# A change to a kernel

A Trainium2 kernel in raw Bass. Each change is traced through the code before it is run; then its result is given, and at the end why.

## The inputs

From the reference program:

~~~python
D_MODEL = 1024
BATCH = 1
SEQ = 1024
DEPTH = 1
MIX_WIDTH = D_MODEL
ATT_WIDTH = MIX_WIDTH // 2
SSD_WIDTH = MIX_WIDTH - ATT_WIDTH
DA_HEADS = 4
DA_HEAD_DIM = ATT_WIDTH // (2 * DA_HEADS)
DA_V_DIM = 2 * DA_HEAD_DIM
ROPE_THETA = 10000.0
Q_BLOCK = 128
SSD_HEAD_DIM = 64
SSD_HEADS = SSD_WIDTH // SSD_HEAD_DIM
SSD_GROUPS = 2
SSD_STATE = 128
SSD_CONV = 4
SSD_CHUNK = 128
PEER_HEADS = 8
PEER_NKEYS = 128
PEER_EXPERTS = PEER_NKEYS * PEER_NKEYS
PEER_TOPK = 16
PEER_DKEY = 256
PEER_TOKEN_BLOCK = 128
LN_EPS = 1e-5
RMS_EPS = 1e-5
QK_COLS = DA_HEADS * 2 * DA_HEAD_DIM
V_COLS = DA_HEADS * DA_V_DIM
SSD_BC = SSD_GROUPS * SSD_STATE
CONV_CH = SSD_WIDTH + 2 * SSD_BC
SPLIT_SIZES = [QK_COLS, QK_COLS, V_COLS, SSD_WIDTH, CONV_CH, SSD_HEADS]
IN_COLS = sum(SPLIT_SIZES)
kernel_name = 'hymba_diffattn_ssd_peer_deepnorm'
~~~

The reference program's inputs, by name, type and shape:

~~~text
x: float32 [1, 1024, 1024]
positions: int32 [1, 1024]
w_in: float32 [1, 1024, 3080]
w_out: float32 [1, 1024, 1024]
lambda_q1: float32 [1, 64]
lambda_k1: float32 [1, 64]
lambda_q2: float32 [1, 64]
lambda_k2: float32 [1, 64]
subln_g: float32 [1, 128]
conv_w: float32 [1, 4, 1024]
conv_b: float32 [1, 1024]
dt_bias: float32 [1, 8]
a_log: float32 [1, 8]
d_skip: float32 [1, 8]
ssd_norm_g: float32 [1, 512]
ln1_g: float32 [1, 1024]
ln1_b: float32 [1, 1024]
peer_wq: float32 [1, 1024, 2048]
peer_keys: float32 [1, 8, 2, 128, 128]
peer_u: float32 [1, 16384, 1024]
peer_v: float32 [1, 16384, 1024]
ln2_g: float32 [1, 1024]
ln2_b: float32 [1, 1024]
~~~

## The kernel

This version passes the check below. Parts that the changes do not touch are left out, as marked.

~~~python
import math
from contextlib import ExitStack
import numpy as np
import concourse.bass as bass
from concourse import mybir
F32 = mybir.dt.float32
U32 = mybir.dt.uint32
I32 = mybir.dt.int32
ALU = mybir.AluOpType
ACT = mybir.ActivationFunctionType
AX = mybir.AxisListType
P = 128
ATT = SSD = 512
DA_HEADS = 4
DA_DIM = 64
DA_V = 128
HALF = DA_DIM // 2
SSD_HEADS = 8
SSD_DIM = 64
CONV = 4
LAMBDA_INIT = 0.8 - 0.6 * math.exp(-0.3 * 0)
RMS_EPS = 1e-5
FAR = -1.0e30
INV_FREQ = np.float32(10000.0) ** (-np.arange(0, DA_DIM, 2, dtype=np.float32) / np.float32(DA_DIM))
TURN = 2 * math.pi
TURN_PARTS = (6.28125, 2029 * 2.0 ** -20, TURN - 6.28125 - 2029 * 2.0 ** -20)
PI_BELOW = 3.1415925
ROUND = 1.5 * 2.0 ** 23
D = 1024
T = 1024
NT = T // P
KC = D // P
HEADS = 8
NKEYS = 128
DKEY = 256
TOPK = 16
SLOTS = HEADS * TOPK
RING = 8
DIAGS = 8
LAG = 6
FIRST_HEADS = HEADS - LAG
FIRST_SLOTS = FIRST_HEADS * TOPK
U_FIRST_RING = 4
NORM_AT = 4
ALPHA = 2.0 ** 0.25
LN_EPS = 1e-5
NEG = -3.0e38
class Choice:
    def __init__(self, sb, tag):
        def buf(name, shape, dt=F32):
            return sb(name + tag, shape, dt)
        self.val = buf("val", [P, 2, TOPK])
        self.idx = buf("idx", [P, 2, TOPK], U32)
# ... lines 54 to 65 left out
def choose_experts(vec, dve, b, scores, ids, sc_done, sc_free, top_free, top_ready):
    dve.wait_ge(sc_done, 1).then_inc(sc_done, -1)
    for c in range(2):
        s = scores[:, c * NKEYS:(c + 1) * NKEYS]
        vec.max(b.val[:, c, 0:8], s)
    dve.drain()
    for c in range(2):
# ... lines 73 to 76 left out
    for c in range(2):
        vec.max(b.val[:, c, 8:16], b.work[:, c, :])
    dve.drain()
    for c in range(2):
        vec.max_index(b.idx[:, c, 8:16], b.val[:, c, 8:16], b.work[:, c, :])
    vec.tensor_tensor(b.cand[:], b.val[:, 0, :].unsqueeze(2).broadcast_to([P, TOPK, TOPK]),
                      b.val[:, 1, :].unsqueeze(1).broadcast_to([P, TOPK, TOPK]), ALU.add)
    dve.drain()
    vec.tensor_copy(b.idx_f[:], b.idx[:])
    dve.wait_ge(top_free, 1).then_inc(top_free, -1)
    flat = b.cand[:].rearrange("p a b -> p (a b)")
    rest = b.work[:].rearrange("p c n -> p (c n)")
    vec.max(b.top[:, 0:8], flat)
    dve.drain()
    vec.max_index(b.pos[:, 0:8], b.top[:, 0:8], flat)
    vec.match_replace(rest, b.top[:, 0:8], flat, NEG)
    dve.drain()
    vec.max(b.top[:, 8:16], rest)
    vec.tensor_scalar(b.neg_max[:], b.top[:, 0:1], -1.0, None, ALU.mult)
    dve.drain().then_inc(top_ready, 1)
# ... lines 97 to 103 left out
    full = [P, 2, TOPK, TOPK]
    vec.tensor_tensor(b.onehot[:], b.ab_f[:].unsqueeze(3).broadcast_to(full),
                      b.iota16[:].unsqueeze(1).unsqueeze(1).broadcast_to(full), ALU.is_equal)
    dve.drain()
    vec.tensor_tensor(b.onehot[:], b.onehot[:], b.idx_f[:].unsqueeze(2).broadcast_to(full), ALU.mult)
    dve.drain()
    vec.tensor_reduce(b.picked[:], b.onehot[:], AX.X, ALU.add)
    dve.drain()
    return vec.scalar_tensor_tensor(out=ids, in0=b.picked[:, 0, :],
                                    scalar=float(NKEYS), in1=b.picked[:, 1, :], op0=ALU.mult, op1=ALU.add)
def build_mixer(nc, x, x_t, positions, w_in, w_out, lambdas, subln_g, conv_w, conv_b, dt_bias, a_log,
                d_skip, ssd_norm_g, ln1_g, ln1_b, x1_dram, x1t_dram, peer_wq, keys_t, peer_u,
                ids_first, exp_first, coef_first, kept):
    vec, act_, mm = nc.vector, nc.scalar, nc.tensor
    with ExitStack() as ctx:
        def sb(name, shape, dt=F32, to=None):
            return (to or ctx).enter_context(nc.sbuf_tensor(name, shape, dt))
        def sem(name):
            return kept.enter_context(nc.semaphore(name))
        def handshake(name):
            return ctx.enter_context(nc.semaphore(name))
        bank = [ctx.enter_context(nc.psum_tensor(f"bank{i}", [P, 512], F32)) for i in range(4)]
        wide = [ctx.enter_context(nc.psum_tensor(f"wide{i}", [P, 1024], F32)) for i in range(2)]
# ... lines 127 to 145 left out
        xbc = sb("xbc", [P, KC, CONV - 1 + T], to=scan)
        dt_raw = sb("dt_raw", [P, NT * SSD_HEADS], to=scan)
        w_dt = sb("w_dt", [P, KC, SSD_HEADS], to=scan)
        cw = sb("cw", [P, KC, CONV], to=scan)
        cb = sb("cb", [P, KC], to=scan)
# ... lines 151 to 161 left out
        prod = sb("prod", [P, 2, ATT // 2], to=scan)
        per_head = [P, NT, SSD_HEADS]
        xs = sb("xs", [P, SSD], to=scan)
        bcs = sb("bcs", [P, 4 * P], to=scan)
        xd = sb("xd", [P, SSD], to=scan)
        xd_end = sb("xd_end", [P, SSD], to=scan)
        decay_in = sb("decay_in", [P, SSD_HEADS, P], to=scan)
        decays = sb("decays", [P, SSD_HEADS, P], to=scan)
        state = sb("state", [P, SSD], to=scan)
        ys = sb("ys", [P, SSD], to=scan)
        sq = sb("sq", [P, SSD], to=scan)
        ss = sb("ss", [P, 2], to=scan)
        rs = sb("rs", [P, 2], to=scan)
        norm_g = sb("norm_g", [P, SSD], to=scan)
        bias_dt = sb("bias_dt", [P, SSD_HEADS], to=scan)
        log_a = sb("log_a", [P, SSD_HEADS], to=scan)
        skip = sb("skip", [P, SSD_HEADS], to=scan)
        e_dt, u_dt, l_dt, dt, a, cs, ecs, dec, etot = (
            sb(n, per_head, to=scan) for n in ("e_dt", "u_dt", "l_dt", "dt", "a", "cs", "ecs", "dec", "etot"))
        chunk_in = [sem(f"chunk_in{i}") for i in range(KC)]
        w_landed = [sem(f"w_landed{i}") for i in range(2)]
        w_free = sem("w_free")
        dt_in = sem("dt_in")
        small_in = sem("small_in")
        act_group = sem("act_group")
        dve_group = sem("dve_group")
        bank_free = [sem(f"bank_free{i}") for i in range(2)]
        dt_by_heads = sem("dt_by_heads")
        dt_copied = sem("dt_copied")
        dt_done = sem("dt_done")
        xbc_ready = sem("xbc_ready")
        conv_ready = sem("conv_ready")
        conv_free = sem("conv_free")
        turns_ready = sem("turns_ready")
        trig_ready = sem("trig_ready")
        lam_ready = sem("lam_ready")
        lam_exped = sem("lam_exped")
        roped_ready = sem("roped_ready")
        roped_free = sem("roped_free")
        vecs_in = sem("vecs_in")
        prep = sem("prep")
        prep_pe = sem("prep_pe")
        exp_done = sem("exp_done")
        prep_act = sem("prep_act")
        cs_done = sem("cs_done")
        xt_done = sem("xt_done")
        xt_free = sem("xt_free")
        z_ready = sem("z_ready")
        state_for_pe = sem("state_for_pe")
        bc_done = sem("bc_done")
        bc_free = sem("bc_free")
        l_in_ready = sem("l_in_ready")
        l_in_free = sem("l_in_free")
        l_done = sem("l_done")
        l_free = sem("l_free")
# ... lines 217 to 219 left out
        decays_ready = sem("decays_ready")
        chunk_free = sem("chunk_free")
        xd_ready = sem("xd_ready")
        mixed_ready = sem("mixed_ready")
        st_done = sem("st_done")
        y_done = sem("y_done")
        y_banks_free = sem("y_banks_free")
        ss_ready = sem("ss_ready")
        rs_ready = sem("rs_ready")
        XT, BC, L, YO, ST, YD = bank[2], bank[3], bank[4], bank[5], bank[6], bank[7]
        flat = "p c h -> p (c h)"
        dt_t = decay_in[0:SSD_HEADS, :, :].rearrange("p h l -> p (h l)")
        def by_head(v):
            return v.unsqueeze(2).broadcast_to([P, SSD_HEADS, SSD_DIM])
        def heads(v):
            return v[:].rearrange("p (h d) -> p h d", d=SSD_DIM)
        blocks = [("xbc", 2048), ("xbc", 2560), ("z", 1536), ("v", 1024), ("k", 512), ("q", 0)]
        steps = 4 * NT
        def stage(step, lag):
            c, rest = divmod(step - 2 - lag, 3)
            return c if rest == 0 and 0 <= c < NT else None
        with nc.Block() as block:
            @block.sync
            def _(sp):
                def load(dst, n, c):
                    return sp.dma_start(dst, w_in[c * P:(c + 1) * P, blocks[n][1]:blocks[n][1] + 512])
# ... lines 246 to 259 left out
            def _(pool):
# ... lines 261 to 275 left out
                pool.wait_ge(step, 1).then_inc(step, -1)
                pool.wait_ge(prep, 1).then_inc(prep, -1)
                for c in range(NT):
                    pool.wait_ge(l_in_free, 1).then_inc(l_in_free, -1)
                    pool.tensor_tensor(decay_in[:], a[:, c, :].unsqueeze(2).broadcast_to([P, SSD_HEADS, P]),
                                       upper[:].unsqueeze(1).broadcast_to([P, SSD_HEADS, P]), ALU.mult).then_inc(l_in_ready, 1)
                    if c:
                        pool.wait_ge(ss_ready, 1).then_inc(ss_ready, -1)
# ... lines 284 to 287 left out
            def _(pe):
                pe.wait_ge(const_ready, 4)
                def channels(c, i):
                    return xbc[:, i, CONV - 1 + c * P:CONV - 1 + (c + 1) * P]
                def turn(n):
                    pe.wait_ge(roped_ready, 1).then_inc(roped_ready, -1)
                    pe.wait_ge(xt_free, 1).then_inc(xt_free, -1)
                    for h in range(DA_HEADS):
                        last = mm.transpose(XT[:, h * P:(h + 1) * P], roped[:, n % 2, h * P:(h + 1) * P], ident[:])
                    last.then_inc(xt_done, 1)
                def decay_half(i):
                    pe.wait_ge(l_free, 1).then_inc(l_free, -1)
                    mm.matmul(L[:], ones[:], decay_in[:, 4 * i:4 * i + 4, :].rearrange("p h l -> p (h l)"), start=True, stop=False)
                    mm.matmul(L[:], ident[:], mask_sl[:].rearrange("p h l -> p (h l)"), start=False, stop=True).then_inc(l_done, 1)
                def scan_stages(s):
                    if (c := stage(s, 3)) is not None:
                        pe.wait_ge(mixed_ready, 1).then_inc(mixed_ready, -1)
                        for h in range(SSD_HEADS):
                            last = mm.matmul(YD[:, h * SSD_DIM:(h + 1) * SSD_DIM], decays[:, h, :], xd[:, h * SSD_DIM:(h + 1) * SSD_DIM],
                                             start=True, stop=True)
                        last.then_inc(y_done, 1)
                    if (c := stage(s, 0)) is not None:
                        pe.wait_ge(xt_free, 1).then_inc(xt_free, -1)
                        for i in range(4):
                            last = mm.transpose(XT[:, i * P:(i + 1) * P], channels(c, i), ident[:])
                        last.then_inc(xt_done, 1)
                        pe.wait_ge(bc_free, 1).then_inc(bc_free, -1)
                        for g in range(2):
                            mm.transpose(BC[:, g * P:(g + 1) * P], channels(c, 4 + g), ident[:])
                        for g in range(2):
                            last = mm.matmul(BC[:, (2 + g) * P:(3 + g) * P], channels(c, 4 + g), channels(c, 6 + g), start=True, stop=True)
                        last.then_inc(bc_done, 1)
                        pe.wait_ge(l_in_ready, 1).then_inc(l_in_ready, -1)
                        decay_half(0)
                    if (c := stage(s, 1)) is not None:
                        decay_half(1)
                        pe.wait_ge(y_banks_free, 1).then_inc(y_banks_free, -1)
                        pe.wait_ge(state_for_pe, 1).then_inc(state_for_pe, -1)
                        for g in range(2):
                            mm.matmul(YO[:, g * 256:(g + 1) * 256], channels(c, 6 + g), state[:, g * 256:(g + 1) * 256], start=True, stop=True)
                    if (c := stage(s, 2)) is not None:
                        pe.wait_ge(xd_ready, 1).then_inc(xd_ready, -1)
                        pe.wait_ge(bcs_for_pe, 1).then_inc(bcs_for_pe, -1)
                        for g in range(2):
                            last = mm.matmul(ST[:, g * 256:(g + 1) * 256], bcs[:, g * P:(g + 1) * P], xd_end[:, g * 256:(g + 1) * 256],
                                             start=True, stop=True)
                        last.then_inc(st_done, 1)
                group = 0
                for n, (kind, _) in enumerate(blocks):
                    slot = n % 2
                    if n:
                        pe.wait_ge(w_landed[slot], 16).then_inc(w_landed[slot], -16)
                    for i in range(8):
                        s = group - 2 * NT
                        if n == 1 and i == 4:
                            pe.wait_ge(dt_copied, 1).then_inc(dt_copied, -1)
                            for t in range(NT):
                                last = mm.transpose(BC[:, t * SSD_HEADS:(t + 1) * SSD_HEADS], dt_t[:, t * P:(t + 1) * P],
                                                    ident[0:SSD_HEADS, 0:SSD_HEADS])
                            last.then_inc(dt_done, 1)
                        if s == 1:
                            pe.wait_ge(prep_pe, 1).then_inc(prep_pe, -1)
                            mm.matmul(YD[:, 0:64], upper[:], a[:].rearrange(flat), start=True, stop=True)
                            mm.matmul(YD[:, 64:128], ones[:], a[:].rearrange(flat), start=True, stop=True).then_inc(cs_done, 1)
                        scan_stages(s)
                        b = group % 2
                        pe.wait_ge(bank_free[b], 1).then_inc(bank_free[b], -1)
                        for c in range(KC):
                            if n == 0 and i == 0:
                                pe.wait_ge(chunk_in[c], 32)
                            if kind == "xbc":
                                lhs = w_ring[:, slot, c, (i // 2) * P:(i // 2 + 1) * P]
                                rhs = xt[:, c, (i % 2) * 512:(i % 2 + 1) * 512]
                            else:
                                lhs, rhs = xt[:, c, i * P:(i + 1) * P], w_ring[:, slot, c, :]
                            last = mm.matmul(bank[b][:], lhs, rhs, start=(c == 0), stop=(c == KC - 1))
                            if n and i == 0 and c == 0:
                                last.then_inc(w_free, 1)
                        last.then_inc(dve_group if kind in "kq" else act_group, 1)
                        group += 1
                        if kind in "kq" and (kind == "q" or i):
                            turn((kind == "q") * 8 + i - 1)
                    if n == 0:
                        pe.wait_ge(dt_in, 16).then_inc(dt_in, -16)
                        for half, out in enumerate((BC, L)):
                            for c in range(KC):
                                last = mm.matmul(out[0:SSD_HEADS, :], w_dt[:, c, :], xt[:, c, half * 512:(half + 1) * 512],
                                                 start=(c == 0), stop=(c == KC - 1))
                        last.then_inc(dt_by_heads, 1)
# ... lines 377 to 379 left out
            def _(act):
                act.dma_start(pos_i[:], positions).then_inc(small_in, 16)
                for i in range(4):
                    act.dma_start(lam_in[:, i, :], lambdas[i].partition_broadcast(P)).then_inc(small_in, 16)
                act.dma_start(cw[:], conv_w).then_inc(small_in, 16)
                act.dma_start(cb[:], conv_b).then_inc(small_in, 16)
                act.dma_start(w_dt[:], w_in[:, 3072:3072 + SSD_HEADS].rearrange("(c p) n -> p c n", p=P)).then_inc(dt_in, 16)
                for dst, src in ((bias_dt, dt_bias), (log_a, a_log), (skip, d_skip), (norm_g, ssd_norm_g)):
                    act.dma_start(dst[:], src.partition_broadcast(P)).then_inc(vecs_in, 16)
                for free in (*bank_free, xt_free, l_free):
                    act.sem_inc(free, 1)
                act.wait_ge(small_in, 16 * 7)
                act.wait_ge(vecs_in, 64)
                act.wait_ge(turns_ready, 1).then_inc(turns_ready, -1)
                act_.activation(trig[:], trig[:], ACT.Sin).then_inc(trig_ready, 1)
                act.wait_ge(lam_ready, 1).then_inc(lam_ready, -1)
                act_.activation(lam_exp[:], lam_dot[:], ACT.Exp).then_inc(lam_exped, 1)
                def smooth(ch):
                    act.wait_ge(conv_ready, 1).then_inc(conv_ready, -1)
                    act_.activation(xbc[:, ch, CONV - 1:], conv[:], ACT.Silu, bias=cb[:, ch:ch + 1])
                    act.drain().then_inc(conv_free, 1)
                def evacuate(dst, func, group):
                    act.wait_ge(act_group, 1).then_inc(act_group, -1)
                    act_.activation(dst, bank[group % 2][:], func).then_inc(bank_free[group % 2], 1)
                for ch in range(KC):
                    for half in range(2):
                        at = CONV - 1 + half * 512
                        evacuate(xbc[:, ch, at:at + 512], ACT.Copy, 2 * ch + half)
                    act.drain().then_inc(xbc_ready, 1)
                    if ch == KC // 2 - 1:
                        act.wait_ge(dt_by_heads, 1).then_inc(dt_by_heads, -1)
                        for half, src in enumerate((BC, L)):
                            act_.activation(dt_t[:, half * 512:(half + 1) * 512], src[0:SSD_HEADS, :], ACT.Copy)
                        act.drain().then_inc(dt_copied, 1)
                    if ch:
                        smooth(ch - 1)
                smooth(KC - 1)
                def keep_turned(n):
                    act.wait_ge(xt_done, 1).then_inc(xt_done, -1)
                    act.sem_inc(roped_free, 1)
                    dst = (k_t if n < NT else q_t)[:, :, (n % NT) * P:(n % NT + 1) * P]
                    act_.activation(dst, XT[:].rearrange("p (h n) -> p h n", h=DA_HEADS), ACT.Copy).then_inc(xt_free, 1)
                def dt_exponentials():
                    act.wait_ge(prep_act, 1).then_inc(prep_act, -1)
                    act_.activation(e_dt[:], e_dt[:], ACT.Exp)
                    act_.activation(log_a[:], log_a[:], ACT.Exp)
                    act.drain().then_inc(exp_done, 1)
                    act.wait_ge(prep_act, 1).then_inc(prep_act, -1)
                    act_.activation(l_dt[:], u_dt[:], ACT.Ln).then_inc(exp_done, 1)
                def decay_exponentials(c, i):
                    act.wait_ge(l_done, 1).then_inc(l_done, -1)
                    for h in range(4 * i, 4 * i + 4):
                        act_.activation(decays[:, h, :], L[:, (h % 4) * P:(h % 4 + 1) * P], ACT.Exp, bias=cs[:, c, h:h + 1])
                    act.drain().then_inc(l_free, 1)
                    act.sem_inc(decays_ready, 1)
                for s in range(steps):
                    if s == 0:
                        dt_exponentials()
                    if s == 1:
                        act.wait_ge(prep_act, 1).then_inc(prep_act, -1)
                        act_.activation(ecs[:], cs[:], ACT.Exp)
                        act_.activation(dec[:], dec[:], ACT.Exp)
                        act_.activation(etot[:], etot[:], ACT.Exp)
                        act.drain().then_inc(exp_done, 1)
                        act.wait_ge(prep_act, 1).then_inc(prep_act, -1)
                    if (c := stage(s, 0)) is not None:
                        act.wait_ge(xt_done, 1).then_inc(xt_done, -1)
                        act.wait_ge(chunk_free, 1).then_inc(chunk_free, -1)
                        act_.activation(xs[:], XT[:], ACT.Copy)
                        act.drain().then_inc(xt_free, 1)
                        act.sem_inc(xs_ready, 1)
                        act.wait_ge(bc_done, 1).then_inc(bc_done, -1)
                        act_.activation(bcs[:], BC[:], ACT.Copy)
                        act.drain().then_inc(bc_free, 1)
                        act.sem_inc(bcs_for_pe, 1)
                        decay_exponentials(c, 0)
                    if (c := stage(s, 1)) is not None:
                        decay_exponentials(c, 1)
                        act.sem_inc(l_in_free, 1)
                    if s < NT:
                        evacuate(z[:, s, :], ACT.Silu, s)
# ... lines 461 to 468 left out
            def _(dve):
# ... lines 470 to 479 left out
                full = [P, NT, HALF]
                vec.tensor_tensor(ang[:], pos_f[:].unsqueeze(2).broadcast_to(full), freq[:].unsqueeze(1).broadcast_to(full), ALU.mult)
                dve.drain()
                for i, quarter in enumerate((0.25, 0.0)):
                    t, n = trig[:, i], whole[:]
                    vec.tensor_scalar(n, ang[:], 1 / TURN, quarter, ALU.mult, ALU.add)
                    dve.drain()
                    vec.tensor_scalar(n, n, ROUND, None, ALU.add)
                    dve.drain()
                    vec.tensor_scalar(n, n, ROUND, None, ALU.subtract)
                    dve.drain()
                    vec.tensor_copy(t, ang[:])
                    for part in TURN_PARTS:
                        dve.drain()
                        vec.scalar_tensor_tensor(out=t, in0=n, scalar=-part, in1=t, op0=ALU.mult, op1=ALU.add)
                    dve.drain()
                    vec.tensor_scalar(t, t, quarter * TURN, PI_BELOW, ALU.add, ALU.min)
                    dve.drain()
                    vec.tensor_scalar(t, t, -PI_BELOW, None, ALU.max)
                dve.drain().then_inc(turns_ready, 1)
                dve.wait_ge(lam_exped, 1).then_inc(lam_exped, -1)
                vec.tensor_tensor(lam[:], lam_exp[:, 0:1], lam_exp[:, 1:2], ALU.subtract)
                dve.drain()
                vec.tensor_scalar(minus_lam[:], lam[:], LAMBDA_INIT, -1.0, ALU.add, ALU.mult)
                for ch in range(KC):
                    dve.wait_ge(xbc_ready, 1).then_inc(xbc_ready, -1)
                    dve.wait_ge(conv_free, 1).then_inc(conv_free, -1)
                    vec.tensor_scalar(conv[:], xbc[:, ch, 0:T], cw[:, ch, 0:1], None, ALU.mult)
                    for i in range(1, CONV):
                        dve.drain()
                        vec.scalar_tensor_tensor(out=conv[:], in0=xbc[:, ch, i:i + T], scalar=cw[:, ch, i:i + 1],
                                                 in1=conv[:], op0=ALU.mult, op1=ALU.add)
                    dve.drain().then_inc(conv_ready, 1)
                dve.wait_ge(dt_done, 1).then_inc(dt_done, -1)
                vec.tensor_copy(dt_raw[:], BC[:, 0:NT * SSD_HEADS])
                dve.drain().then_inc(bc_free, 1)
                dve.wait_ge(trig_ready, 1).then_inc(trig_ready, -1)
                dve.sem_inc(roped_free, 2)
                vec.memset(state[:], 0.0).then_inc(state_for_pe, 1)
                dve.sem_inc(l_in_free, 1)
                dve.sem_inc(chunk_free, 1)
                dve.sem_inc(y_banks_free, 1)
                dve.wait_ge(vecs_in, 64)
                raw = dt_raw[:].rearrange("p (c h) -> p c h", h=SSD_HEADS)
                vec.tensor_tensor(raw, raw, bias_dt[:].unsqueeze(1).broadcast_to(per_head), ALU.add)
                dve.drain()
                vec.tensor_scalar(u_dt[:], raw, -1.0, None, ALU.mult)
                dve.drain()
                vec.tensor_tensor(e_dt[:], raw, u_dt[:], ALU.min)
                dve.drain().then_inc(prep_act, 1)
                dve.wait_ge(exp_done, 1).then_inc(exp_done, -1)
                vec.tensor_scalar(u_dt[:], e_dt[:], 1.0, None, ALU.add)
                dve.drain().then_inc(prep_act, 1)
                vec.tensor_scalar(dt[:], u_dt[:], -1.0, None, ALU.add)
                dve.drain()
                vec.tensor_tensor(e_dt[:], e_dt[:], dt[:], ALU.subtract)
                dve.wait_ge(exp_done, 1).then_inc(exp_done, -1)
                vec.reciprocal(u_dt[:], u_dt[:])
                dve.drain()
                vec.tensor_tensor(e_dt[:], e_dt[:], u_dt[:], ALU.mult)
                vec.tensor_scalar(dt[:], raw, 0.0, None, ALU.max)
                dve.drain()
                vec.tensor_tensor(dt[:], dt[:], e_dt[:], ALU.add)
                dve.drain()
                vec.tensor_tensor(dt[:], dt[:], l_dt[:], ALU.add)
                vec.tensor_scalar(log_a[:], log_a[:], -1.0, None, ALU.mult)
                dve.drain()
                vec.tensor_tensor(a[:], dt[:], log_a[:].unsqueeze(1).broadcast_to(per_head), ALU.mult)
                dve.drain().then_inc(prep, 1)
                dve.sem_inc(prep_pe, 1)
                dve.wait_ge(cs_done, 1).then_inc(cs_done, -1)
                both = YD[:, 0:128].rearrange("p (k c h) -> p k c h", k=2, h=SSD_HEADS)
                vec.tensor_copy(cs[:], both[:, 0])
                vec.tensor_copy(etot[:], both[:, 1])
                dve.drain()
                vec.tensor_tensor(dec[:], etot[:], cs[:], ALU.subtract)
                dve.drain().then_inc(prep_act, 1)
                dve.wait_ge(exp_done, 1).then_inc(exp_done, -1)
                vec.tensor_scalar(cs[:], cs[:], -1.0, None, ALU.mult)
                dve.drain().then_inc(prep_act, 1)
                def rope(n):
                    t, b = n % NT, n % 2
                    dve.wait_ge(dve_group, 1).then_inc(dve_group, -1)
                    src = bank[b][:].rearrange("p (g two n) -> p g two n", two=2, n=HALF)
                    dst = roped[:, n % 2, :].rearrange("p (g two n) -> p g two n", two=2, n=HALF)
                    part = [P, 2 * DA_HEADS, HALF]
                    cos = trig[:, 0, t, :].unsqueeze(1).broadcast_to(part)
                    sin = trig[:, 1, t, :].unsqueeze(1).broadcast_to(part)
                    p0, p1 = (prod[:, i, :].rearrange("p (g n) -> p g n", n=HALF) for i in range(2))
                    dve.wait_ge(roped_free, 1).then_inc(roped_free, -1)
                    vec.tensor_tensor(p0, src[:, :, 1, :], sin, ALU.mult)
                    vec.tensor_tensor(p1, src[:, :, 0, :], sin, ALU.mult)
                    vec.tensor_tensor(dst[:, :, 0, :], src[:, :, 0, :], cos, ALU.mult)
                    vec.tensor_tensor(dst[:, :, 1, :], src[:, :, 1, :], cos, ALU.mult)
                    dve.drain().then_inc(bank_free[b], 1)
                    vec.tensor_tensor(dst[:, :, 0, :], dst[:, :, 0, :], p0, ALU.subtract)
                    vec.tensor_tensor(dst[:, :, 1, :], dst[:, :, 1, :], p1, ALU.add)
                    dve.drain().then_inc(roped_ready, 1)
                for s in range(steps):
                    if (c := stage(s, 3)) is not None:
# ... lines 580 to 583 left out
                        vec.tensor_tensor(ys[:], ys[:], YD[:], ALU.add)
                        dve.drain().then_inc(y_banks_free, 1)
                        dve.sem_inc(chunk_free, 1)
                        vec.tensor_tensor(ys[:], ys[:], sq[:], ALU.add)
                        dve.drain()
# ... lines 589 to 597 left out
                    if (c := stage(s, 0)) is not None:
                        dve.wait_ge(xs_ready, 1).then_inc(xs_ready, -1)
                        vec.tensor_tensor(heads(xd), heads(xs), by_head(dt[:, c, :]), ALU.mult)
                        dve.drain()
                        vec.tensor_tensor(heads(xd_end), heads(xd), by_head(dec[:, c, :]), ALU.mult)
                        dve.drain().then_inc(xd_ready, 1)
                    for g in range(2):
                        if (c := stage(s, 1 + g)) is not None:
                            dve.wait_ge(decays_ready, 1).then_inc(decays_ready, -1)
                            vec.tensor_tensor(decays[:, 4 * g:4 * g + 4, :], decays[:, 4 * g:4 * g + 4, :],
                                              bcs[:, (2 + g) * P:(3 + g) * P].unsqueeze(1).broadcast_to([P, 4, P]), ALU.mult)
                            if g:
                                dve.drain().then_inc(mixed_ready, 1)
                    if (c := stage(s, 2)) is not None:
                        dve.wait_ge(st_done, 1).then_inc(st_done, -1)
                        vec.tensor_tensor(heads(state), heads(state), by_head(etot[:, c, :]), ALU.mult)
                        dve.drain()
                        vec.tensor_tensor(state[:], state[:], ST[:], ALU.add)
                        dve.drain().then_inc(state_for_pe, 1)
                    if (c := stage(s, 4)) is not None:
                        dve.wait_ge(rs_ready, 1).then_inc(rs_ready, -1)
# ... lines 619 to 706 left out
        SC, TP, PV, OP = wide, bank[0:2], bank[2], bank[3]
        items = NT * DA_HEADS
        CHOICE = 15
        last_step = items - 1 + 12
        def choice(n, lag):
            g, rest = divmod(n - CHOICE - lag, DA_HEADS)
            return g if rest == 0 and 0 <= g < HEADS // 2 else None
        def products(n):
            def count(k):
                if k < CHOICE + 7:
                    return 0
                return (2, 2, 3, 4)[k % DA_HEADS]
            done = sum(count(k) for k in range(n))
            return range(min(done, FIRST_SLOTS), min(done + count(n), FIRST_SLOTS))
        def tail(n, lag):
            t, rest = divmod(n - lag, DA_HEADS)
            return t if rest == 0 and 0 <= t < NT else None
        with nc.Block() as block:
            @block.sync
# ... lines 726 to 728 left out
                def load_pair(g):
                    part = slice(g * 2 * DKEY, (g + 1) * 2 * DKEY)
                    sp.dma_start(wq_pair[:], peer_wq[:, part].rearrange("(c p) n -> p c n", p=P)).then_inc(wq_in, 16)
                    sp.dma_start(keys_pair[:], keys_t[:, part]).then_inc(wq_in, 16)
# ... lines 733 to 780 left out
            def _(pe):
                def scores(n):
                    t, h = divmod(n, DA_HEADS)
                    keys = (t + 1) * P
                    for c in range(2):
                        rows = slice(c * DA_DIM, (c + 1) * DA_DIM)
                        pe.wait_ge(sc_free[c], 1).then_inc(sc_free[c], -1)
                        for k0 in range(0, keys, 512):
                            k1 = min(keys, k0 + 512)
                            diagonal = k1 == keys
                            last = mm.matmul(SC[c][:, k0:k1], q_t[rows, h, t * P:(t + 1) * P], k_t[rows, h, k0:k1],
# ... lines 792 to 795 left out
                def turn(n):
                    t = n // DA_HEADS
                    pe.wait_ge(w_ready, 1).then_inc(w_ready, -1)
                    for h2 in range(t // 4 + 1):
                        pe.wait_ge(t_free[h2], 1).then_inc(t_free[h2], -1)
                        for k in range(4 * h2, min(4 * h2 + 4, t + 1)):
                            last = mm.transpose(TP[h2][:, (k % 4) * P:(k % 4 + 1) * P], probs0[:, n % 3, k * P:(k + 1) * P], ident[:])
                        last.then_inc(t_done[h2], 1)
                def weigh(n):
                    t, h = divmod(n, DA_HEADS)
                    if h == 0:
                        pe.wait_ge(pv_free, 1).then_inc(pv_free, -1)
                    pe.wait_ge(wt_ready, 1).then_inc(wt_ready, -1)
                    for k in range(t + 1):
                        last = mm.matmul(PV[:, h * P:(h + 1) * P], wt[:, n % 2, k, :], val[:, k, h * P:(h + 1) * P],
                                         start=(k == 0), stop=(k == t))
                    if h == DA_HEADS - 1:
                        last.then_inc(pv_done, 1)
                for n in range(last_step + 1):
# ... lines 815 to 846 left out
                    if (t := tail(n, 10)) is not None:
                        if t == 0:
                            pe.wait_ge(w_out_in, 32)
                        pe.wait_ge(mix_ready, 1).then_inc(mix_ready, -1)
                        for half in range(2):
                            if half == 0 and choice(n, 3) is not None:
                                pe.wait_ge(pair_for_pe, 1).then_inc(pair_for_pe, -1)
                            else:
                                pe.wait_ge(op_free, 1).then_inc(op_free, -1)
                            for c in range(KC):
                                last = mm.matmul(OP[:], mix_t[:, c, :], w_ring[:, half, c, :],
                                                 start=(c == 0), stop=(c == KC - 1))
                            last.then_inc(op_done, 1)
# ... lines 860 to 868 left out
            def _(act):
# ... lines 870 to 873 left out
                for n in range(last_step + 1):
                    if n < items:
                        keys = (n // DA_HEADS + 1) * P
                        for c in range(2):
                            act.wait_ge(mx_ready[c], 1).then_inc(mx_ready[c], -1)
                            act_.activation((probs0[:, n % 3] if c == 0 else probs1[:, n % 2])[:, 0:keys], SC[c][:, 0:keys], ACT.Exp, bias=mx[:, n % 2, c:c + 1],
                                            scale=DA_DIM ** -0.5, accum_out=rsum[:, n % 3, c:c + 1])
                            act.drain().then_inc(sc_free[c], 1)
                        act.sem_inc(probs_ready, 1)
                    for which in range(2):
                        if (g := choice(n, 6 + which)) is not None:
                            act.wait_ge(top_ready, 1).then_inc(top_ready, -1)
                            act_.activation(exp_first[:, (2 * g + which) * TOPK:(2 * g + which + 1) * TOPK], b.top[:], ACT.Exp,
                                            bias=b.neg_max[:, 0:1]).then_inc(top_free, 1)
                    if 2 <= n < items + 2:
                        m = n - 2
                        t = m // DA_HEADS
                        for h2 in range(t // 4 + 1):
                            k0, k1 = 4 * h2, min(4 * h2 + 4, t + 1)
                            act.wait_ge(t_done[h2], 1).then_inc(t_done[h2], -1)
                            act_.activation(wt[:, m % 2, k0:k1, :].rearrange("p k n -> p (k n)"), TP[h2][:, 0:(k1 - k0) * P], ACT.Copy)
                            act.drain().then_inc(t_free[h2], 1)
                        act.sem_inc(wt_ready, 1)
                    if tail(n, 6) is not None:
                        act.wait_ge(pv_done, 1).then_inc(pv_done, -1)
                        for h in range(DA_HEADS):
                            part = slice(h * DA_V, (h + 1) * DA_V)
                            act_.activation(att[:, part], PV[:, part], ACT.Copy, scale=rinv[:, tail(n, 6) % 2, h, 0:1])
                        act.drain().then_inc(pv_free, 1)
                        act.sem_inc(att_copied, 1)
# ... lines 904 to 921 left out
                    if choice(n, 0) is not None:
                        act.wait_ge(q_done, 1).then_inc(q_done, -1)
                        act_.activation(q_pair[:], OP[:], ACT.Copy).then_inc(q_copied, 1)
                    if choice(n, 1) is not None:
                        act.wait_ge(qt_done, 1).then_inc(qt_done, -1)
                        act_.activation(qt_pair[:], OP[:], ACT.Copy).then_inc(qt_copied, 1)
                    if choice(n, 2) is not None:
                        act.wait_ge(pair_scored, 1).then_inc(pair_scored, -1)
# ... lines 930 to 934 left out
                act.wait_ge(dots_ready, 1).then_inc(dots_ready, -1)
                act_.activation(dots_first[:], dots_first[:], ACT.Gelu).then_inc(gelu_ready, 1)
            @block.vector
            def _(dve):
# ... lines 939 to 1040 left out
def refine_rsqrt(nc, dve, out, var, std, tmp):
    vec = nc.vector
    vec.reciprocal(out, std)
    dve.drain()
    vec.tensor_tensor(tmp, out, out, ALU.mult)
    dve.drain()
    vec.tensor_tensor(tmp, tmp, var, ALU.mult)
    dve.drain()
    vec.tensor_scalar(tmp, tmp, -0.5, 1.5, ALU.mult, ALU.add)
    dve.drain()
    vec.tensor_tensor(out, out, tmp, ALU.mult)
    dve.drain()
def build_experts(nc, x1_dram, x1t_dram, ids_first, exp_first, coef_first, peer_wq, keys_t, peer_u, peer_v, ln2_g, ln2_b, out):
    with ExitStack() as ctx:
        def sb(name, shape, dt=F32):
            return ctx.enter_context(nc.sbuf_tensor(name, shape, dt))
        def ps(name, shape):
            return ctx.enter_context(nc.psum_tensor(name, shape, F32))
        def sem(name):
            return ctx.enter_context(nc.semaphore(name))
# ... lines 1061 to 1134 left out
        def rounds(eng, body):
            body(1, True, True, False)
            with eng.Fori(2, NT) as r:
                body(r, True, True, True)
            body(NT, False, True, True)
            body(NT + 1, False, False, True)
        def groups(r, eng, group, turn):
            for g in range(LAG):
                group(g, g % 2, True)
            turn()
            with eng.Fori(LAG // 2, HEADS // 2) as half:
                for par in range(2):
                    group(half * 2 + par, par, not (isinstance(r, int) and r == NT))
# ... lines 1148 to 1150 left out
            def round_(r, sel, v, ended):
                if sel:
                    sp.wait_ge(sel_free, 1).then_inc(sel_free, -1)
                    sp.dma_start(x1t_sel[:].rearrange("p c n -> p (c n)"),
                                 x1t_dram[bass.ds(r * P, P), :]).then_inc(sel_in, 16)
                if ended:
                    sp.wait_ge(y_ready, 1).then_inc(y_ready, -1)
                    sp.dma_start(out[bass.ds((r - 2) * P, P), :], y[:]).then_inc(y_free, 16)
                if sel:
                    sp.wait_ge(xu_free, 1).then_inc(xu_free, -1)
                    sp.dma_start(x1_u[:], x1_dram[bass.ds(r * P, P), :]).then_inc(xu_in, 16)
# ... lines 1162 to 1188 left out
            def gather(ring, slot, table, ids, par, j, landed):
                pool.indirect_dma_start(ring[:, slot, :], None, table,
                                        bass.IndirectOffsetOnAxis(ap=ids[:, par, j:j + 1], axis=0))\
                    .then_inc(landed[slot], 16)
# ... lines 1193 to 1230 left out
                def turn():
                    pass
                def group(g, par, u):
                    def add_rows(j0, j1):
                        for j in range(j0, j1):
                            slot = j % RING
                            pe.wait_ge(diag_ready, 1).then_inc(diag_ready, -1)
                            pe.wait_ge(v_landed[slot], (((r - 1) * HEADS + g) * (TOPK // RING) + j // RING + 1) * 16)
                            nc.tensor.matmul(acc[0][:], diag[:, j % DIAGS, :], v_ring[:, slot, 0:512],
                                             start=False, stop=False, skip_group_check=True)\
                                .then_inc(diag_free, 1)
                            nc.tensor.matmul(acc[1][:], diag[:, j % DIAGS, :], v_ring[:, slot, 512:1024],
                                             start=False, stop=False, skip_group_check=True)\
                                .then_inc(v_free, 1)
# ... lines 1245 to 1284 left out
                    def diagonals(j0, j1):
                        for j in range(j0, j1):
                            act.wait_ge(diag_free, 1).then_inc(diag_free, -1)
                            nc.scalar.activation(diag[:, j % DIAGS, :], ident[:], ACT.Copy,
                                                 scale=coef_v[:, par, j:j + 1]).then_inc(diag_ready, 1)
# ... lines 1290 to 1378 left out
                def turn():
                    dve.wait_ge(opened, 1).then_inc(opened, -1)
                    if sel:
                        dve.sem_inc(xu_free, 1)
                        dve.wait_ge(xu_in, 16).then_inc(xu_in, -16)
                        dve.sem_inc(xu_for_pe, 1)
# ... lines 1385 to 1389 left out
_INS = ['x', 'x_t', 'positions', 'w_in', 'w_out', 'lambda_q1', 'lambda_k1', 'lambda_q2', 'lambda_k2', 'subln_g', 'conv_w',
        'conv_b', 'dt_bias', 'a_log', 'd_skip', 'ssd_norm_g', 'ln1_g', 'ln1_b', 'peer_wq', 'peer_keys', 'peer_u', 'peer_v',
        'ln2_g', 'ln2_b']
def build(nc, x, x_t, positions, w_in, w_out, lambda_q1, lambda_k1, lambda_q2, lambda_k2, subln_g, conv_w, conv_b, dt_bias,
          a_log, d_skip, ssd_norm_g, ln1_g, ln1_b, peer_wq, peer_keys, peer_u, peer_v, ln2_g, ln2_b, out):
    x1_dram = nc.dram_tensor("x1_rows", (T, D), F32).ap()
    x1t_dram = nc.dram_tensor("x1_tiles_t", (T, D), F32).ap()
    with ExitStack() as kept:
        ids_first = kept.enter_context(nc.sbuf_tensor("ids_first", [P, SLOTS], U32))
        exp_first = kept.enter_context(nc.sbuf_tensor("exp_first", [P, SLOTS], F32))
        coef_first = kept.enter_context(nc.sbuf_tensor("coef_first", [P, FIRST_SLOTS], F32))
        build_mixer(nc, x, x_t, positions, w_in, w_out, (lambda_q1, lambda_k1, lambda_q2, lambda_k2), subln_g, conv_w, conv_b,
                    dt_bias, a_log, d_skip, ssd_norm_g, ln1_g, ln1_b, x1_dram, x1t_dram, peer_wq, peer_keys, peer_u,
                    ids_first, exp_first, coef_first, kept)
        build_experts(nc, x1_dram, x1t_dram, ids_first, exp_first, coef_first, peer_wq, peer_keys, peer_u, peer_v, ln2_g, ln2_b, out)
def kernel(**inputs):
# ... lines 1406 to 1415 left out
    for name in _INS:
        arrays[f"in_{name}_dram"] = np.ascontiguousarray(a[name])
        args.append(nc.dram_tensor(f"in_{name}_dram", a[name].shape, mybir.dt.from_np(a[name].dtype), kind="ExternalInput").ap())
    args.append(nc.dram_tensor("out_0_dram", (T, D), F32, kind="ExternalOutput").ap())
# ... lines 1420 to 1423 left out
~~~

## The check

Each version is built for the chip and then run in the instruction-level simulator with its race detector on. The run must end, and the outputs must be finite and agree with the reference within bounds. A version can fail by a data race, a semaphore race, a deadlock, NaN or inf, wrong values, a read of memory that it has not written, or a refusal by the build. The simulator fills memory that was never written with NaN and refuses most reads of bytes that still belong to an earlier tile.

## Change 1, to the kernel above

~~~diff
--- before.py
+++ after.py
@@ -186,6 +186,7 @@
         act_group = sem("act_group")
         dve_group = sem("dve_group")
         bank_free = [sem(f"bank_free{i}") for i in range(2)]
+        xbc_smooth = sem("xbc_smooth")
         dt_by_heads = sem("dt_by_heads")
         dt_copied = sem("dt_copied")
         dt_done = sem("dt_done")
@@ -349,6 +350,7 @@
                             pe.wait_ge(prep_pe, 1).then_inc(prep_pe, -1)
                             mm.matmul(YD[:, 0:64], upper[:], a[:].rearrange(flat), start=True, stop=True)
                             mm.matmul(YD[:, 64:128], ones[:], a[:].rearrange(flat), start=True, stop=True).then_inc(cs_done, 1)
+                            pe.wait_ge(xbc_smooth, 1)
                         scan_stages(s)
                         b = group % 2
                         pe.wait_ge(bank_free[b], 1).then_inc(bank_free[b], -1)
@@ -401,8 +403,17 @@
                 def evacuate(dst, func, group):
                     act.wait_ge(act_group, 1).then_inc(act_group, -1)
                     act_.activation(dst, bank[group % 2][:], func).then_inc(bank_free[group % 2], 1)
+                def dt_exponentials():
+                    act.wait_ge(prep_act, 1).then_inc(prep_act, -1)
+                    act_.activation(e_dt[:], e_dt[:], ACT.Exp)
+                    act_.activation(log_a[:], log_a[:], ACT.Exp)
+                    act.drain().then_inc(exp_done, 1)
+                    act.wait_ge(prep_act, 1).then_inc(prep_act, -1)
+                    act_.activation(l_dt[:], u_dt[:], ACT.Ln).then_inc(exp_done, 1)
                 for ch in range(KC):
                     for half in range(2):
+                        if ch == KC - 1 and half:
+                            dt_exponentials()
                         at = CONV - 1 + half * 512
                         evacuate(xbc[:, ch, at:at + 512], ACT.Copy, 2 * ch + half)
                     act.drain().then_inc(xbc_ready, 1)
@@ -414,18 +425,12 @@
                     if ch:
                         smooth(ch - 1)
                 smooth(KC - 1)
+                act.sem_inc(xbc_smooth, 1)
                 def keep_turned(n):
                     act.wait_ge(xt_done, 1).then_inc(xt_done, -1)
                     act.sem_inc(roped_free, 1)
                     dst = (k_t if n < NT else q_t)[:, :, (n % NT) * P:(n % NT + 1) * P]
                     act_.activation(dst, XT[:].rearrange("p (h n) -> p h n", h=DA_HEADS), ACT.Copy).then_inc(xt_free, 1)
-                def dt_exponentials():
-                    act.wait_ge(prep_act, 1).then_inc(prep_act, -1)
-                    act_.activation(e_dt[:], e_dt[:], ACT.Exp)
-                    act_.activation(log_a[:], log_a[:], ACT.Exp)
-                    act.drain().then_inc(exp_done, 1)
-                    act.wait_ge(prep_act, 1).then_inc(prep_act, -1)
-                    act_.activation(l_dt[:], u_dt[:], ACT.Ln).then_inc(exp_done, 1)
                 def decay_exponentials(c, i):
                     act.wait_ge(l_done, 1).then_inc(l_done, -1)
                     for h in range(4 * i, 4 * i + 4):
@@ -433,8 +438,6 @@
                     act.drain().then_inc(l_free, 1)
                     act.sem_inc(decays_ready, 1)
                 for s in range(steps):
-                    if s == 0:
-                        dt_exponentials()
                     if s == 1:
                         act.wait_ge(prep_act, 1).then_inc(prep_act, -1)
                         act_.activation(ecs[:], cs[:], ACT.Exp)
@@ -501,7 +504,47 @@
                 vec.tensor_tensor(lam[:], lam_exp[:, 0:1], lam_exp[:, 1:2], ALU.subtract)
                 dve.drain()
                 vec.tensor_scalar(minus_lam[:], lam[:], LAMBDA_INIT, -1.0, ALU.add, ALU.mult)
+                def prepare_steps():
+                    dve.wait_ge(dt_done, 1).then_inc(dt_done, -1)
+                    vec.tensor_copy(dt_raw[:], BC[:, 0:NT * SSD_HEADS])
+                    dve.drain().then_inc(bc_free, 1)
+                    dve.wait_ge(trig_ready, 1).then_inc(trig_ready, -1)
+                    dve.sem_inc(roped_free, 2)
+                    vec.memset(state[:], 0.0).then_inc(state_for_pe, 1)
+                    dve.sem_inc(l_in_free, 1)
+                    dve.sem_inc(chunk_free, 1)
+                    dve.sem_inc(y_banks_free, 1)
+                    dve.wait_ge(vecs_in, 64)
+                    raw = dt_raw[:].rearrange("p (c h) -> p c h", h=SSD_HEADS)
+                    vec.tensor_tensor(raw, raw, bias_dt[:].unsqueeze(1).broadcast_to(per_head), ALU.add)
+                    dve.drain()
+                    vec.tensor_scalar(u_dt[:], raw, -1.0, None, ALU.mult)
+                    dve.drain()
+                    vec.tensor_tensor(e_dt[:], raw, u_dt[:], ALU.min)
+                    dve.drain().then_inc(prep_act, 1)
+                    dve.wait_ge(exp_done, 1).then_inc(exp_done, -1)
+                    vec.tensor_scalar(u_dt[:], e_dt[:], 1.0, None, ALU.add)
+                    dve.drain().then_inc(prep_act, 1)
+                    vec.tensor_scalar(dt[:], u_dt[:], -1.0, None, ALU.add)
+                    dve.drain()
+                    vec.tensor_tensor(e_dt[:], e_dt[:], dt[:], ALU.subtract)
+                    dve.wait_ge(exp_done, 1).then_inc(exp_done, -1)
+                    vec.reciprocal(u_dt[:], u_dt[:])
+                    dve.drain()
+                    vec.tensor_tensor(e_dt[:], e_dt[:], u_dt[:], ALU.mult)
+                    vec.tensor_scalar(dt[:], raw, 0.0, None, ALU.max)
+                    dve.drain()
+                    vec.tensor_tensor(dt[:], dt[:], e_dt[:], ALU.add)
+                    dve.drain()
+                    vec.tensor_tensor(dt[:], dt[:], l_dt[:], ALU.add)
+                    vec.tensor_scalar(log_a[:], log_a[:], -1.0, None, ALU.mult)
+                    dve.drain()
+                    vec.tensor_tensor(a[:], dt[:], log_a[:].unsqueeze(1).broadcast_to(per_head), ALU.mult)
+                    dve.drain().then_inc(prep, 1)
+                    dve.sem_inc(prep_pe, 1)
                 for ch in range(KC):
+                    if ch == KC - 1:
+                        prepare_steps()
                     dve.wait_ge(xbc_ready, 1).then_inc(xbc_ready, -1)
                     dve.wait_ge(conv_free, 1).then_inc(conv_free, -1)
                     vec.tensor_scalar(conv[:], xbc[:, ch, 0:T], cw[:, ch, 0:1], None, ALU.mult)
@@ -510,43 +553,6 @@
                         vec.scalar_tensor_tensor(out=conv[:], in0=xbc[:, ch, i:i + T], scalar=cw[:, ch, i:i + 1],
                                                  in1=conv[:], op0=ALU.mult, op1=ALU.add)
                     dve.drain().then_inc(conv_ready, 1)
-                dve.wait_ge(dt_done, 1).then_inc(dt_done, -1)
-                vec.tensor_copy(dt_raw[:], BC[:, 0:NT * SSD_HEADS])
-                dve.drain().then_inc(bc_free, 1)
-                dve.wait_ge(trig_ready, 1).then_inc(trig_ready, -1)
-                dve.sem_inc(roped_free, 2)
-                vec.memset(state[:], 0.0).then_inc(state_for_pe, 1)
-                dve.sem_inc(l_in_free, 1)
-                dve.sem_inc(chunk_free, 1)
-                dve.sem_inc(y_banks_free, 1)
-                dve.wait_ge(vecs_in, 64)
-                raw = dt_raw[:].rearrange("p (c h) -> p c h", h=SSD_HEADS)
-                vec.tensor_tensor(raw, raw, bias_dt[:].unsqueeze(1).broadcast_to(per_head), ALU.add)
-                dve.drain()
-                vec.tensor_scalar(u_dt[:], raw, -1.0, None, ALU.mult)
-                dve.drain()
-                vec.tensor_tensor(e_dt[:], raw, u_dt[:], ALU.min)
-                dve.drain().then_inc(prep_act, 1)
-                dve.wait_ge(exp_done, 1).then_inc(exp_done, -1)
-                vec.tensor_scalar(u_dt[:], e_dt[:], 1.0, None, ALU.add)
-                dve.drain().then_inc(prep_act, 1)
-                vec.tensor_scalar(dt[:], u_dt[:], -1.0, None, ALU.add)
-                dve.drain()
-                vec.tensor_tensor(e_dt[:], e_dt[:], dt[:], ALU.subtract)
-                dve.wait_ge(exp_done, 1).then_inc(exp_done, -1)
-                vec.reciprocal(u_dt[:], u_dt[:])
-                dve.drain()
-                vec.tensor_tensor(e_dt[:], e_dt[:], u_dt[:], ALU.mult)
-                vec.tensor_scalar(dt[:], raw, 0.0, None, ALU.max)
-                dve.drain()
-                vec.tensor_tensor(dt[:], dt[:], e_dt[:], ALU.add)
-                dve.drain()
-                vec.tensor_tensor(dt[:], dt[:], l_dt[:], ALU.add)
-                vec.tensor_scalar(log_a[:], log_a[:], -1.0, None, ALU.mult)
-                dve.drain()
-                vec.tensor_tensor(a[:], dt[:], log_a[:].unsqueeze(1).broadcast_to(per_head), ALU.mult)
-                dve.drain().then_inc(prep, 1)
-                dve.sem_inc(prep_pe, 1)
                 dve.wait_ge(cs_done, 1).then_inc(cs_done, -1)
                 both = YD[:, 0:128].rearrange("p (k c h) -> p k c h", k=2, h=SSD_HEADS)
                 vec.tensor_copy(cs[:], both[:, 0])
~~~

### Trace

1. The diff, in order.
   - `xbc_smooth = sem("xbc_smooth")`: one new semaphore, held by `kept`.
   - PE: at `s == 1`, after the two `YD` matmuls, adds `pe.wait_ge(xbc_smooth, 1)`.
   - ACT: `dt_exponentials` is defined earlier and called at `ch == 7`, `half == 1`, ahead of the evacuation of group 15. It touches `e_dt`, `log_a`, `u_dt`, `l_dt`, `prep_act`, `exp_done`.
   - ACT: `sem_inc(xbc_smooth, 1)` follows `smooth(KC - 1)`. The old definition and the `s == 0` call go.
   - DVE: the block from `dt_done` to `prep_pe` becomes `prepare_steps()`, run before channel 7's convolution. It touches, among others, `dt_raw`, BC, `state`, `u_dt`, `e_dt`, `dt`, `log_a`, `a`, and `bc_free`, `roped_free`, `state_for_pe`, `l_in_free`, `chunk_free`, `y_banks_free`, `prep`, `prep_pe`.

2. Names. `prepare_steps` assigns only `raw`; the rest are closures over `build_mixer` or the block. No later printed line uses `raw`. The left-out DVE lines cannot be checked for it. On ACT the definition now precedes its call.

3. Can DVE reach `prepare_steps` and pass `dt_done`? DVE at channel 6 needs the seventh `xbc_ready`, given after groups 12 and 13 are evacuated, and `conv_free` from `smooth(5)`, which ACT runs right after. `dt_done` is raised by PE at `n == 1, i == 4`, which is group 12, before that group's matmuls. It needs `dt_copied`, given by ACT at `ch == 3` after `dt_by_heads`, which follows group 7. `dt_by_heads`, `dt_copied` and `dt_done` all precede group 13, so DVE gets through.

4. Does ACT reach the exponentials while DVE waits for `exp_done`? At `ch == 7, half == 0` ACT evacuates group 14. PE's group 14 needs `bank_free[0]` from the evacuation of group 12, already done. ACT then waits for `prep_act`. DVE raises it after the `min`, having waited only for `dt_done`, `trig_ready` (ACT's early Sin) and `vecs_in >= 64` (DMAs queued at ACT's start). ACT runs both Exps and raises `exp_done` on a drain. DVE writes `u_dt`, drains, raises `prep_act`; ACT runs Ln and raises `exp_done` on the activation itself. The exchange needs neither `xbc_ready` 8 nor `conv_ready` 7, so no circle forms.

5. Then ACT evacuates group 15, raises the eighth `xbc_ready`, and runs `smooth(6)` on channel 6's `conv_ready`, raised before `prepare_steps`. DVE takes `xbc_ready` and that `conv_free`, convolves channel 7, and ACT runs `smooth(7)`. PE computes group 15 with `bank_free[1]` from group 13 and group 16 with `bank_free[0]` from group 14. Neither needs the later steps.

6. PE at `s == 1` is group 17. It waits for `prep_pe`, writes `YD[:, 0:128]`, raises `cs_done`, then waits for `xbc_smooth`. That needs only group 15's evacuation and DVE's channel 7, both independent of PE's group 17. DVE waits for `cs_done` only after channel 7, so it does not block `smooth(7)`. The start of the scan is free of deadlock.

7. Which orders did the old placement carry? Formerly `smooth(7)` came before `exp_done`, hence before `prep_pe`, hence before PE's first `channels(c, i)` reads. Now `prep_pe` may come before channels 6 and 7 are smoothed. Can PE transpose unsmoothed `xbc`? `stage(s, 0)` is first non-None at `s = 2` with `c = 0`; at `s = 1` the quotient is -1 and is rejected. The new wait stands in PE's stream at `s = 1`. Its increment follows `act.drain().then_inc(conv_free, 1)` inside `smooth(7)`, and the Trainium skill (PSUM page) says a drain waits for the engine to go fully idle. All eight channels are written by then.

8. Does anything else rely on that lost edge? The Pool engine waits for `prep` and `l_in_free`, then writes `decay_in`, possibly while channel 7 is being convolved. `dt_t` is an alias of `decay_in[0:8]`: ACT wrote it before `dt_copied`, PE read it before `dt_done`, and DVE raises `l_in_free` after waiting for `dt_done`. So both older accesses precede Pool's write. Pool reads `a` after a DVE drain. Pool's lines 261 to 275 are left out, but they stand before its wait on `prep`.

9. BC and L. DVE's copy of `BC[:, 0:64]` follows `dt_done`, and PE next writes BC at `s = 2` behind `bc_free`. Between groups 12 and 18 PE writes only banks 0 and 1 plus YD. L was read by ACT before `dt_copied`, and the next L write is in `decay_half(0)` at `s = 2`, behind `l_in_ready`. The earlier DVE read meets no other engine in that bank.

10. YD: PE's writes at `s == 1` follow `prep_pe`, and DVE reads after `cs_done`. PE's next YD write is at `stage(s, 3)`, `s = 5`, behind `mixed_ready`, which DVE raises after its `cs` and `etot` copies. Closed by DVE's program order with the drains.

11. Early credits: `roped_free` 2, `chunk_free`, `y_banks_free`, `state_for_pe` 1. `xs` is first written at `s = 2`, and `state` is read by PE at `s = 3` behind the memset's own increment. `state`, `dt_raw`, `a` and the `per_head` tensors are separate allocations from one stack, so the earlier writes overwrite nothing printed. `conv`'s declaration is left out.

12. Semaphore counts. `prep_act` receives increments 1 and 2 inside the exchange, with DVE waiting for `exp_done` between them. Increment 3 comes only after `cs_done`, and DVE has consumed the second `exp_done` by then, so ACT's second wait cannot take it. `exp_done` alternates the same way. While ACT sits in the exponentials, `act_group` may gain group 15's increment, but group 14's was already consumed. `xbc_smooth` has one increment, one wait and no decrement; staying in `kept`, its value 1 is not handed to another name in the experts' part.

13. DVE hazards at the seams. Channel 6 ends in a drain before `prepare_steps`, which itself ends in a drain before channel 7. Channel 7's drain precedes the `cs` copies. Inside the moved block every dependent pair keeps its drain or `exp_done` wait. On ACT, Exp of `log_a` follows its `vecs_in` wait, and DVE negates `log_a` after `exp_done`.

14. Weighing. The riskiest new access is PE's transpose of channels 6 and 7 at `s = 2`, closed by `pe.wait_ge(xbc_smooth, 1)` together with the drain in `smooth`. No circle, race or miscounted semaphore was found. The remaining doubt is the left-out lines and the total number of semaphores, which grows by one. The forecast is that it passes.

Verdict before the run: it passes the check (chance of passing: 90 in 100).

### Result

The version passed the check.

## Why change 1 passed

A near version failed with a data race:

~~~text
RaceCondition: Single-core race (core 0)
READ(xbc) without proper synchronization with prior op WRITE(xbc) which is Activation instruction #42, but this READ is only synchronized with Activation instructions through #41.
Prior Instruction I-1073 : ACT Activation out=[dt.float32@xbc_set+6165:[[8216, 128], [1, 1024]]] in=[dt.float32@conv_set:[[1024, 128], [1, 1024]], dt.float32@cb_set+6:[[8, 128], [1, 1]], 1, 0] func=ActivationFunctionType.Silu 
[cut]
~~~

From that version to this one:

~~~diff
--- before.py
+++ after.py
@@ -187,4 +187,5 @@
         dve_group = sem("dve_group")
         bank_free = [sem(f"bank_free{i}") for i in range(2)]
+        xbc_smooth = sem("xbc_smooth")
         dt_by_heads = sem("dt_by_heads")
         dt_copied = sem("dt_copied")
@@ -350,4 +351,5 @@
                             mm.matmul(YD[:, 0:64], upper[:], a[:].rearrange(flat), start=True, stop=True)
                             mm.matmul(YD[:, 64:128], ones[:], a[:].rearrange(flat), start=True, stop=True).then_inc(cs_done, 1)
+                            pe.wait_ge(xbc_smooth, 1)
                         scan_stages(s)
                         b = group % 2
@@ -424,4 +426,5 @@
                         smooth(ch - 1)
                 smooth(KC - 1)
+                act.sem_inc(xbc_smooth, 1)
                 def keep_turned(n):
                     act.wait_ge(xt_done, 1).then_inc(xt_done, -1)
~~~

The easiest thing to break was PE's first read of smoothed `xbc`. In the passing kernel `smooth(KC - 1)` preceded `dt_exponentials()` on ACT, so `exp_done` and then `prep_pe` also carried the smoothing order to PE. The move puts the exponentials before `smooth(6)` and `smooth(7)`, and `prep_pe` loses that meaning. `pe.wait_ge(xbc_smooth, 1)` at `s == 1` restores the edge. Its increment follows the drain in `smooth(KC - 1)`, and the first reads come at `s == 2`.

The near version lacks only the semaphore, this wait and its increment. Its message names a Silu write at `xbc_set+6165` with bias `cb_set+6`. One channel takes 3 + 1024 = 1027 elements, and 6 × 1027 + 3 = 6165, so the write is `smooth(6)`. The message does not print the reader. It is likely PE's `mm.matmul` into BC, whose moving operand is `channels(c, 6 + g)` with `c = 0`, `g = 0`. PE was ordered only through #41, likely the group 15 evacuation, which PE meets through `bank_free[1]` at group 17. The deciding rule comes from the message and the code: a read on another engine needs a wait that covers the producing write. The PSUM page of the Trainium skill supports the drain as a completion signal.

On a chip. No chip run of this version is shown, and a pass in the simulator leaves that open.

The trace in hindsight. The forecast was right. Step 7 decided it: it found the order lost by the move and closed it with the new wait, and the near version's race confirms that the danger was real.

Step 14 is false at "PE's transpose of channels 6 and 7 at `s = 2`". The transposes read channels 0 to 3 and 4 to 5; channels 6 and 7 are the moving operand of the BC matmuls, `channels(c, 6 + g)`. The same wait covers them.

The pass settles, for the simulator, the doubts about left-out lines and the semaphore total. Steps 2, 8 and 11 each marked something as unprinted: later DVE uses of `raw`, Pool's lines before `prep`, and the declaration of `conv`.

To carry over. When a block is moved ahead of other work on the same engine, check whether its completion semaphore also told a reader that the overtaken writes were done, and look for a new wait placed after the last of those writes and before the first read.
